# A change to a kernel

A Trainium2 kernel in Tile. Each change is traced through the code before it is run; then its result is given, and at the end why.

## The inputs

From the reference program:

~~~python
D_MODEL = 1024
BATCH = 1
SEQ = 512
DEPTH = 2
DEC_BATCH = 1
DEC_SEQ = 32
PAST_LEN = 256
CHUNK = 64
N_EVEN = (DEPTH + 1) // 2
N_ODD = DEPTH // 2
PLE_DIM = 256
RMS_EPS = 1e-6
A_WIDTH = 512
A_CONV = 3
B_WIDTH = 512
S5_GROUP = 16
S5_GROUPS = B_WIDTH // S5_GROUP
S5_STATE = 64
S5_BLOCK = 128
C_HEADS = 8
C_HEAD_DIM = 64
C_WIDTH = C_HEADS * C_HEAD_DIM
Q_BLOCK = 128
D_HEADS = 8
D_WIDTH = 512
D_HEAD_DIM = D_WIDTH // D_HEADS
GMLP_CHUNK = 128
D_FF = 2816
FFN_CONV = 3
EVEN_IN = 3 * A_WIDTH + B_WIDTH
ODD_IN = 3 * C_WIDTH + C_HEADS + 2 * D_WIDTH
MASK_VALUE = -1e30
kernel_name = "hybrid_streaming_encoder_step"
_first_inputs = setup_inputs
_narrow_inputs = setup_inputs
~~~

The reference program's inputs, by name, type and shape:

~~~text
x_prompt: float32 [1, 512, 1024]
x_sample: float32 [1, 32, 1024]
p_prompt: float32 [2, 1, 512, 256]
p_sample: float32 [2, 1, 32, 256]
cache_conv_a: float32 [1, 1, 2, 512]
state_ssm_re: float32 [1, 1, 32, 64]
state_ssm_im: float32 [1, 1, 32, 64]
cache_k: float32 [1, 1, 256, 8, 64]
cache_v: float32 [1, 1, 256, 8, 64]
cache_logf: float32 [1, 1, 256, 8]
cache_ffn_conv: float32 [2, 1, 2, 5632]
g_mix_pre: float32 [2, 1024]
g_mix_post: float32 [2, 1024]
g_ffn_pre: float32 [2, 1024]
g_ffn_post: float32 [2, 1024]
w_even_in: float32 [1, 1024, 2048]
w_conv_a: float32 [1, 3, 512]
s5_a_re: float32 [1, 32, 64]
s5_a_im: float32 [1, 32, 64]
s5_log_dt: float32 [1, 32]
s5_b_re: float32 [1, 32, 64, 16]
s5_b_im: float32 [1, 32, 64, 16]
s5_c_re: float32 [1, 32, 16, 64]
s5_c_im: float32 [1, 32, 16, 64]
s5_d: float32 [1, 32, 16]
w_glu: float32 [1, 512, 512]
w_even_out: float32 [1, 1024, 1024]
w_odd_in: float32 [1, 1024, 2568]
b_forget: float32 [1, 8]
w_spatial: float32 [1, 8, 128, 128]
b_spatial: float32 [1, 8, 128]
g_gmlp_v: float32 [1, 512]
w_odd_out: float32 [1, 1024, 1024]
w_ffn_up: float32 [2, 1024, 5632]
w_ffn_conv: float32 [2, 3, 5632]
w_ffn_down: float32 [2, 2816, 1024]
w_ple: float32 [2, 256, 1024]
w_ple_gate: float32 [2, 1024, 1024]
~~~

## The kernel

This version passes the check below. Parts that the changes do not touch are left out, as marked.

~~~python
from contextlib import ExitStack
import numpy as np
import concourse.bass as bass
import concourse.tile as tile
from concourse import mybir
from concourse._compat import with_exitstack
F32 = mybir.dt.float32
F32R = mybir.dt.float32r
I32 = mybir.dt.int32
AF = mybir.ActivationFunctionType
OP = mybir.AluOpType
PSUM = bass.MemoryType.PSUM
D = 1024
SEQ = 512
DEC = 32
T = SEQ + 2 + DEC
S0 = SEQ + 2
HALVES = ((0, 256), (256, T - 256))
NUP = 44
NG = 22
FF_PARTS = ((0, 8), (8, 16), (16, 22))
M = 137
# ... lines 23 to 27 left out
PC = {}
# ... lines 29 to 39 left out
def units():
    u = [("w_even_in", i, 8) for i in range(16)]
    u += [("w_glu", i, 8) for i in range(2)]
    u += [("w_even_out", i, 8) for i in range(8)]
    for layer in range(2):
        for p, (a, b) in enumerate(FF_PARTS):
            u += [("w_up%d" % layer, i, 8) for i in range(2 * a, 2 * b)]
            u += [("w_down%d_%d" % (layer, p), i, b - a) for i in range(8)]
        u += [("w_ple%d" % layer, i, 8) for i in range(2)]
# ... lines 49 to 55 stand in the diff
    nc = tc.nc
    vec, act, pool_e, pe = nc.vector, nc.scalar, nc.gpsimd, nc.tensor
    const = ctx.enter_context(tc.tile_pool(name="const", bufs=1))
    main = ctx.enter_context(tc.tile_pool(name="main", bufs=1))
    small = ctx.enter_context(tc.tile_pool(name="small", bufs=2))
# ... lines 61 to 79 stand in the diff
    ucur = [0]
    def take(n):
        i = ucur[0]
        ucur[0] += n
        return list(range(i, i + n))
    def mm_job(ps, u, ks, xh, xl, c0, n, k0=0):
        wh, wl = loaded[u]
        last = len(ks) - 1
        for i, k in enumerate(ks):
            h_ = xh[:, k, c0:c0 + n]
# ... lines 90 to 108 stand in the diff
            mm_job(ps, us[i], range(K), xh, xl, off, w)
            consume(half, i, ps[:, :w])
            if i == n - 1 and after[half] is not None:
                after[half]()
    prm = const.tile([128, NPRM], F32, tag="prm", name="prm")
    nc.sync.dma_start(prm, A["prm"])
    cst = const.tile([128, NCST], F32, tag="cst", name="cst")
    nc.gpsimd.dma_start(cst, A["cst"])
    ident = cst[:, 0:128]
    mask_p = cst[:, 128:256]
    mask_s = cst[:, 256:288]
    ones = const.tile([128, 1], F32, tag="ones", name="ones")
    vec.memset(ones, 1.0)
    mhalf = const.tile([128, 4], F32, tag="mhalf", name="mhalf")
    vec.memset(mhalf, -0.5)
    zero = const.tile([128, 8], F32, tag="zero", name="zero")
    vec.memset(zero, 0.0)
# ... lines 126 to 133 stand in the diff
    def new_h():
        return main.tile([128, 8, T], F32, tag="h", name="h")
    def src_x(half):
        return Xh, Xl, HALVES[half][0]
    class Stat:
        def __init__(self, half):
            self.half, self.ss = half, None
        def add(self, src, scale=None):
            w = HALVES[self.half][1]
            first = self.ss is None
            t = small.tile([128, T - 256], F32, tag="ss%d" % self.half if first else "sq", name="sq",
                           bufs=1 if first else 2)
            act.activation(t[:, :w], src, AF.Square)
            if first:
# ... lines 148 to 165 stand in the diff
            rB = small.tile([128, T - 256], F32, tag="rB%d" % self.half, name="rB")
            act.activation(rB[:, :w], rp[:, :w], AF.Copy)
            return rB[:, :w]
    def split_x(k, c0, n, src, g=None):
        xh_, xl_ = Xh[:, k, c0:c0 + n], Xl[:, k, c0:c0 + n]
        act.activation(xh_, src, AF.Copy, scale=1.0 if g is None else g)
        if g is None:
            vec.tensor_tensor(xl_, src, xh_, op=OP.subtract)
        else:
            vec.scalar_tensor_tensor(xl_, src, g, xh_, op0=OP.mult, op1=OP.subtract)
    def residual(half, h, y, gpost, rB, gnext, want_stat):
# ... lines 177 to 183 stand in the diff
        if want_stat:
# ... lines 185 to 210 stand in the diff
        def conv_w(tap, ct):
            return P("conv_f", (layer * 3 + tap) * NUP + ct)
        st = [Stat(0), Stat(1)]
        for p, (f0, f1) in enumerate(FF_PARTS):
            gt = [[ff.tile([128, 8, w], F32R, tag="g%d%s" % (half, s), name="g%s" % s, bufs=1)
                   for s in "hl"] for half, (_, w) in enumerate(HALVES)]
            def c_up(half, i, ps, f0=f0, gt=gt):
                w = HALVES[half][1]
                f, kind = f0 + i // 2, i % 2
# ... lines 220 to 232 stand in the diff
                vec.scalar_tensor_tensor(t, U[:, 1:1 + w], conv_w(1, ct), t, op0=OP.mult, op1=OP.add)
                vec.scalar_tensor_tensor(t, U[:, 0:w], conv_w(0, ct), t, op0=OP.mult, op1=OP.add)
                if half == 1:
                    fo = fout[:, layer, ct].rearrange("p (a b) -> p a b", a=2)
                    pool_e.tensor_copy(fo[:, 0], U[:, 256:258])
                    pool_e.tensor_copy(fo[:, 1], U[:, w:w + 2])
                if kind == 0:
                    act.activation(t, t, AF.Gelu_apprx_tanh)
                    cg[half][f] = t
                else:
                    g = cg[half].pop(f)
                    vec.tensor_tensor(g, g, t, op=OP.mult)
# ... lines 245 to 254 stand in the diff
                    vec.tensor_tensor(yk, yk, ps, op=OP.add)
                if p == len(FF_PARTS) - 1:
# ... lines 257 to 267 stand in the diff
            nc.sync.dma_start(dbg["h_ffn%d" % layer], h)
        praw = ff.tile([128, 2, T], F32, tag="g0l", name="praw", bufs=1)
        nc.sync.dma_start(praw, A["p"][layer])
        phl = ff.tile([128, 2, 2, T], F32R, tag="g1l", name="phl", bufs=1)
        ph, pl = phl[:, 0], phl[:, 1]
        act.activation(ph, praw, AF.Copy)
        vec.tensor_tensor(pl, praw, ph, op=OP.subtract)
        us = take(2)
        prefetch(us[1])
        emb = []
        for half, (c0, w) in enumerate(HALVES):
# ... lines 279 to 284 left out
        st = [Stat(0), Stat(1)]
        def c_gate(half, j, ps):
            c0, w = HALVES[half]
            hk = h[:, j, c0:c0 + w]
# ... lines 289 to 292 left out
            vec.tensor_tensor(hk, hk, t, op=OP.add)
            if next_g is None:
                nc.sync.dma_start(A["o_y"][:, j, c0:c0 + w], hk)
            else:
                st[half].add(hk)
        res = [None, None]
        def a_gate(half):
            def f():
                if next_g is None:
                    return
# ... lines 303 to 320 stand in the diff
        rB = [None, None]
        rB2 = [None, None]
        for half, (c0, w) in enumerate(HALVES):
            for k in range(8):
# ... lines 325 to 331 stand in the diff
        UUh = main.tile([128, 2, 16 * M], F32, tag="h", name="UUh")
        UU = UUh[:, 0].rearrange("p (f j m) -> p f j m", f=4, j=4)
        U4 = UUh[:, 1].rearrange("p (q m) -> p q m", q=16)
        pool_e.memset(UU[:, :, :, 128:129], 0.0)
        def c_u(half, f, ps):
            r = rB[half].rearrange("p (m j) -> p m j", j=2)
            if half == 0:
                vec.tensor_tensor(UU[:, f, :, 0:64].rearrange("p j m -> p m j"),
                                  ps.rearrange("p (m j) -> p m j", j=4),
                                  rB[0].rearrange("p (m j) -> p m j", j=4), op=OP.mult)
# ... lines 342 to 357 left out
        def ts(a, s1, op0, s2=None, op1=None, out=None):
# ... lines 359 to 390 left out
        p2 = float(np.float32(np.pi - p1).view(np.int32) & ~0xFFF)
        p2 = float(np.int32(p2).view(np.float32))
# ... lines 393 to 398 left out
        tt(q, q, OP.mult, out=q)
        sg = ts(q, -2.0, OP.mult, 1.0, OP.add, out=q)
        r2 = tt(ph, ph, OP.mult)
# ... lines 402 to 406 left out
        sv(sn, 1.0, ph, OP.add, OP.mult, out=sn)
        tt(sn, sg, OP.mult, out=sn)
        sv(cs, 1.0, sg, OP.add, OP.mult, out=cs)
        pw = s5.tile([128, 5, 2, 16], F32, tag="pw", name="pw")
        tt(mag, cs, OP.mult, out=pw[:, 1, 0])
        tt(mag, sn, OP.mult, out=pw[:, 1, 1])
# ... lines 413 to 426 left out
        e4 = (new(), new())
# ... lines 428 to 435 left out
        tt(den, d2, OP.add, out=den)
# ... lines 437 to 439 left out
        tt(fr, d2, OP.add, out=fr)
        tt(fr, den, OP.mult, out=fr)
        fi = tt(pw[:, 1, 1], ar, OP.mult)
# ... lines 443 to 470 stand in the diff
        seg = s5.tile([128, M], F32, tag="seg", name="seg")
# ... lines 472 to 486 stand in the diff
            t = pt([128, 2, 16, 16], "bt")
            vec.tensor_tensor(t[:, 0], raw[:, 0], bq(fr), op=OP.mult)
            vec.tensor_tensor(t[:, 1], raw[:, 1], bq(fi), op=OP.mult)
            vec.tensor_tensor(bb[:, 0], t[:, 0], t[:, 1], op=OP.subtract)
            vec.tensor_tensor(t[:, 0], raw[:, 1], bq(fr), op=OP.mult)
            vec.tensor_tensor(t[:, 1], raw[:, 0], bq(fi), op=OP.mult)
            vec.tensor_tensor(bb[:, 1], t[:, 0], t[:, 1], op=OP.add)
            act.activation(bb[:, 2], bb[:, 1], AF.Copy, scale=-1.0)
            act.activation(bb[:, 3], bb[:, 0], AF.Copy)
            act.activation(raw[:, 0], raw[:, 2], AF.Copy)
            act.activation(raw[:, 1], raw[:, 3], AF.Copy, scale=-1.0)
            act.activation(raw[:, 3], raw[:, 2], AF.Copy, scale=-1.0)
            act.activation(raw[:, 2], raw[:, 1], AF.Copy)
        def prep_c(tau):
            if tau == 0:
                for g in range(2):
# ... lines 503 to 519 stand in the diff
            for j in range(3):
                t = [s5.tile([128, 2, 4, 16], F32, tag="gt", name="gt", bufs=2) for _ in range(2)]
                for i in range(2):
                    p_ = pw[:, 3 - j, i, q0:q0 + 4][:, None, :, None].to_broadcast([128, 2, 4, 16])
                    vec.tensor_tensor(t[i], bb[:, 2 * i:2 * i + 2, q0:q0 + 4], p_, op=OP.mult)
                for g in range(2):
                    s = slice(g * 64, g * 64 + 64)
                    vec.tensor_tensor(G[s, :, :, j, g * 16:g * 16 + 16], t[0][s], t[1][s], op=OP.add)
# ... lines 528 to 585 left out
        def back(s):
            q0 = 2 * s
            sp = SP.pop(s)
            ps = aux.tile([128, 512], F32, tag="y", name="yp", bufs=1)
            for i in range(2):
                o = ps[:, i * M:i * M + M]
                for r in range(2):
                    pe.matmul(o, Cm[:, r, q0 + i, 1:5].rearrange("p t c -> p (t c)"), sp[:, r, i, 0:M],
                              start=(r == 0), stop=False)
# ... lines 595 to 601 stand in the diff
        for ch in range(4):
            prep_g(ch)
        def shuffle(back_):
            for blk in range(4):
                for j in range(4):
                    a = UU[blk * 32:blk * 32 + 32, :, j, :]
# ... lines 608 to 614 stand in the diff
        def c_a(half, i, ps):
            c0, w = HALVES[half]
            f, kind = i // 3, i % 3
            if kind == 0:
                gct[half] = small.tile([128, T - 256], F32, tag="gc%d" % half, name="gct", bufs=1)
                vec.tensor_tensor(gct[half][:, :w], ps, rB2[half], op=OP.mult)
            elif kind == 1:
                if half == 0:
                    XCs[f] = s5.tile([128, T + 2], F32, tag="XC", name="XC", bufs=2)
                XC = XCs[f]
                vec.tensor_tensor(XC[:, 2 + c0:2 + c0 + w], ps, gct[half][:, :w], op=OP.mult)
                if half == 0:
                    pool_e.memset(XC[:, 0:2], 0.0)
                else:
                    o, _ = PC["hist_a"]
                    pool_e.tensor_copy(XC[:, S0:S0 + 2], prm[:, o + f:o + 8:4])
                    pool_e.tensor_copy(co[:, f, 0:2], XC[:, SEQ:SEQ + 2])
                    pool_e.tensor_copy(co[:, f, 2:4], XC[:, T:T + 2])
            else:
                XC = XCs[f]
                yv = ya[:, f, c0:c0 + w]
                vec.tensor_tensor(yv, ps, rB[half], op=OP.mult)
                t = small.tile([128, T - 256], F32, tag="sq", name="t", bufs=2)
                t = t[:, :w]
                act.activation(t, XC[:, 2 + c0:2 + c0 + w], AF.Copy, scale=P("conv_a", 8 + f))
                vec.scalar_tensor_tensor(t, XC[:, 1 + c0:1 + c0 + w], P("conv_a", 4 + f), t,
                                         op0=OP.mult, op1=OP.add)
                vec.scalar_tensor_tensor(t, XC[:, c0:c0 + w], P("conv_a", f), t,
                                         op0=OP.mult, op1=OP.add)
                vec.tensor_tensor(yv, yv, t, op=OP.mult)
        def a_a(half):
            def f():
                c0, w = HALVES[half]
                for k in range(4):
                    split_x(k, c0, w, ya[:, k, c0:c0 + w])
            return f
        def each(n):
            if n % 2 == 1 and 3 <= n < 19:
# ... lines 653 to 659 stand in the diff
        GG = [s5.tile([128, 4, 4 * M], F32R, tag="E", name="GG", bufs=2) for _ in range(2)]
        Uf = UUh[:, 0].rearrange("p (f x) -> p f x", f=4)
        for f in range(4):
            act.activation(GG[0][:, f], Uf[:, f], AF.Copy)
            vec.tensor_tensor(GG[1][:, f], Uf[:, f], GG[0][:, f], op=OP.subtract)
        z = zero.rearrange("p (a b) -> p a b", a=4)
        act.activation(Xh[:, 4:8, SEQ:S0], z, AF.Copy)
        act.activation(Xl[:, 4:8, SEQ:S0], z, AF.Copy)
        us = take(2)
        prefetch(us[1])
        for jh in range(2):
            for o in range(4):
                ps = mm.tile([128, 512], F32, tag="mm", name="ps")
                mm_job(ps, us[o // 2], range(4), GG[0], GG[1], jh * 2 * M, 2 * M, k0=4 * (o % 2))
                t = small.tile([128, 2 * M], F32, tag="sq", name="t", bufs=2)
                act.activation(t, ps[:, 0:2 * M], AF.Tanh, scale=0.5)
                vec.scalar_tensor_tensor(t, t, 1.0, Uf[:, o, jh * 2 * M:(jh + 1) * 2 * M],
                                         op0=OP.add, op1=OP.mult)
                tv = t.rearrange("p (j m) -> p j m", j=2)
                for a, b, m0, m1 in ((0, SEQ, 0, 128), (S0, T, SS0, M)):
                    xh_ = Xh[:, 4 + o, a:b].rearrange("p (m j) -> p j m", j=4)[:, 2 * jh:2 * jh + 2]
                    xl_ = Xl[:, 4 + o, a:b].rearrange("p (m j) -> p j m", j=4)[:, 2 * jh:2 * jh + 2]
# ... lines 682 to 690 stand in the diff
            return aux.tile([128, 512], F32, tag="sc", name="sc", bufs=2)
        kT, qT, vT, VD, uT = [at.tile([128, 4, T], F32, tag=n, name=n) for n in ("kT", "qT", "vT", "VD", "uT")]
        VT = at.tile([128, 4, 512], F32, tag="VT", name="VT")
        VS = at.tile([32, 2, 512], F32, tag="VS", name="VS")
        kS = at.tile([128, 4, 288], F32, tag="kS", name="kS")
        vC = at.tile([128, 2, 512], F32, tag="vC", name="vC")
        ws = at.tile([128, 8, 128], F32, tag="ws", name="ws")
        bs = at.tile([128, 4, 128], F32, tag="bs", name="bs")
        F = at.tile([8, 2, SEQ], F32, tag="F", name="F")
# ... lines 700 to 710 left out
        pool_e.affine_select(ws, ws, pattern=[[0, 8], [1, 128]], compare_op=OP.is_ge, fill=0.0, base=0,
                             channel_multiplier=-1)
        lf = at.tile([8, T], F32, tag="lf", name="lf")
        st = [Stat(0), Stat(1)]
        def c_in(half, i, ps):
# ... lines 716 to 724 left out
            vec.scalar_tensor_tensor(o, ps, 0.125 if dst is qT else 1.0, rB[half], op0=OP.mult, op1=OP.mult)
            if dst is kT and half == 1:
                pool_e.tensor_copy(kS[:, j, 256:288], kT[:, j, S0:T])
            if i == 3 and half == 1:
                nc.sync.dma_start(A["o_k"], kT)
            if i == 12 and half == 1:
                nc.sync.dma_start(A["o_v"], vT)
                to_tokens(vT, VT, VS[:, 0])
# ... lines 733 to 739 stand in the diff
                    if half == 1:
                        nc.sync.dma_start(A["o_gv"], VD[:, :, S0:T])
        def to_tokens(src, dst, dst_s):
            for b in range(5):
                a, n = (b * 128, 128) if b < 4 else (S0, DEC)
                ps = sc()
                for i in range(4):
                    pe.transpose(ps[:n, i * 128:i * 128 + 128], src[:, i, a:a + n], ident)
                act.activation(dst[:, b] if b < 4 else dst_s, ps[:n], AF.Copy)
        def forget():
            x = lf[:, :]
            a, b = [at.tile([8, T], F32, tag="pT", name="ab", bufs=2) for _ in range(2)]
# ... lines 752 to 777 left out
        def softmax(S, n):
# ... lines 779 to 781 left out
            act.activation(S[:, :n], S[:, :n], AF.Exp, bias=mx[:, 1:2], accum_out=mx[:, 2:3])
            vec.reciprocal(mx[:, 3:4], mx[:, 2:3])
            dg = at.tile([128, 128], F32, tag="dg", name="dg", bufs=2)
            vec.tensor_scalar(dg, ident, mx[:, 3:4], None, op0=OP.mult)
            return dg
        Gb = {}
        av = {}
        def attend(i, b):
            n = (b + 1) * 128
            for hh in range(2):
                h_ = 2 * i + hh
                s = slice(hh * 64, hh * 64 + 64)
                if b == 0:
                    ps = sc()
                    pe.matmul(ps, ident[0:8, h_:h_ + 1].to_broadcast([8, 128]), F[:, 1], start=True, stop=True)
                    Gb[h_] = at.tile([128, SEQ], F32, tag="Gb", name="Gb", bufs=3)
                    act.activation(Gb[h_], ps, AF.Copy)
                ps = sc()
                pe.matmul(ps[:, :n], qT[s, i, b * 128:n], kT[s, i, 0:n], start=True, stop=True)
                S = at.tile([128, SEQ], F32, tag="S", name="S", bufs=3)
                vec.scalar_tensor_tensor(S[:, :n], Gb[h_][:, :n], fq[:, b, h_:h_ + 1], ps[:, :n],
                                         op0=OP.add, op1=OP.add)
                vec.tensor_tensor(S[:, b * 128:n], S[:, b * 128:n], mask_p, op=OP.add)
                dg = softmax(S, n)
                pp = aux.tile([128, 512], F32, tag="pp", name="pp", bufs=1)
                for k in range(b + 1):
# ... lines 808 to 820 stand in the diff
                ps = sc()
                pe.matmul(ps[:, 0:288], sel[:, g], Fs[:, 1], start=True, stop=True)
                G_ = at.tile([128, SEQ], F32, tag="Gb", name="Gb", bufs=3)
                act.activation(G_[:, 0:288], ps[:, 0:288], AF.Copy)
                ps = sc()
                for r in range(4):
                    i, hh = divmod(4 * g + r, 2)
                    s = slice(hh * 64, hh * 64 + 64)
                    pe.matmul(ps[32 * r:32 * r + 32, 0:288], qT[s, i, S0:T], kS[s, i], start=True, stop=True,
                              tile_position=(hh * 64, 32 * r))
                S = at.tile([128, SEQ], F32, tag="S", name="S", bufs=3)
# ... lines 832 to 835 left out
                pp = aux.tile([128, 512], F32, tag="pp", name="pp", bufs=1)
                for k, n in ((0, 128), (1, 128), (2, 32)):
                    pe.matmul(pp[:n, k * 128:k * 128 + 128], S[:, k * 128:k * 128 + n], dg, start=True, stop=True)
                pT = at.tile([128, SEQ], F32, tag="pT", name="pT", bufs=2)
                act.activation(pT[:, 0:256], pp[:, 0:256], AF.Copy)
                act.activation(pT[0:32, 256:384], pp[0:32, 256:384], AF.Copy)
                if g == 0:
                    av_ = aux.tile([128, 512], F32, tag="av", name="av", bufs=1)
                for r in range(4):
                    h_ = 4 * g + r
                    i, hh = divmod(h_, 2)
                    for k in range(3):
                        n = 128 if k < 2 else 32
                        v_ = vC[:, k] if k < 2 else VS[:, 0]
                        pe.matmul(av_[hh * 64:hh * 64 + 64, i * 32:i * 32 + 32], v_[:, h_ * 64:h_ * 64 + 64],
# ... lines 851 to 915 stand in the diff
    pad = np.zeros((2, D), np.float32)
    def feat(x):
        return np.ascontiguousarray(x.T.reshape(-1, 128, x.shape[0]).transpose(1, 0, 2))
    A["x"] = feat(np.concatenate([f["x_prompt"][0], pad, f["x_sample"][0]]))
    A["p"] = np.stack([feat(np.concatenate([f["p_prompt"][l, 0], pad[:, :256], f["p_sample"][l, 0]]))
                       for l in range(2)])
    def blocks(w, cols=None):
        K, N = w.shape
        b = w.reshape(K // 128, 128, N // 128, 128).transpose(2, 1, 0, 3)
        return np.ascontiguousarray(b if cols is None else b[cols])
    def quads(w):
        b = blocks(w)
        n, _, k, _ = b.shape
# ... lines 929 to 997 left out
def host_results(o):
# ... lines 999 to 1003 left out
    ff = o["o_ffn"].transpose(1, 3, 2, 0).reshape(2, 1, 4, 2 * NG * 128)
# ... lines 1005 to 1016 left out
    A = {n: nc.dram_tensor("in_" + n, a.shape, F32, kind="ExternalInput").ap() for n, a in H.items()}
    for n, shape in OUTS.items():
        A[n] = nc.dram_tensor("out_" + n, shape, F32, kind="ExternalOutput").ap()
# ... lines 1020 to 1024 left out
~~~

## The check

Each version is built for the chip and then run in the instruction-level simulator with its race detector on. The run must end, and the outputs must be finite and agree with the reference within bounds. A version can fail by a data race, a semaphore race, a deadlock, NaN or inf, wrong values, a read of memory that it has not written, or a refusal by the build. The simulator fills memory that was never written with NaN and refuses most reads of bytes that still belong to an earlier tile. Tile gives a tile its slot at its first write; tiles of one tag take their slots in the order in which the code first writes them, while other ready work may be reordered; a deadlock over slots is found when the kernel is built.

## Change 1, to the kernel above

~~~diff
--- before.py
+++ after.py
@@ -49,7 +49,7 @@
         u += [("w_gate%d" % layer, i, 8) for i in range(8)]
         if layer == 0:
             u += [("w_odd_in", i, 8) for i in range(21)]
-            u += [("w_odd_out", i, 8) for i in range(8)]
+            u += [("w_odd_out", i, 8) for _ in range(2) for i in range(8)]
     return u
 @with_exitstack
 def trunk_kernel(ctx: ExitStack, tc: tile.TileContext, A: dict, dbg=None):
@@ -61,19 +61,21 @@
     mm = ctx.enter_context(tc.tile_pool(name="mm", bufs=4, space=PSUM))
     ulist = units()
     loaded = []
-    wsc = {}
-    def wscope(stack, name, n, bufs, raws):
-        wsc["pool"] = stack.enter_context(tc.tile_pool(name=name, bufs=bufs))
-        wsc["raws"], wsc["end"] = raws, len(loaded) + n
-        wsc["ahead"] = 2 if bufs > 5 else 1
+    wmain = ctx.enter_context(tc.tile_pool(name="wmain", bufs=4))
+    wsc = {"extra": None, "n": 0, "end": 0}
+    def wscope(n, extra=None):
+        wsc["extra"], wsc["n"], wsc["end"] = extra, 0, wsc["end"] + n
     def prefetch(i):
-        wpool = wsc["pool"]
         while len(loaded) <= min(i, wsc["end"] - 1):
+            n, ex = wsc["n"], wsc["extra"]
+            wsc["n"] += 1
+            wp = ex if ex is not None and n // 4 % 2 else wmain
+            rp, rb = (ex, 1) if ex is not None and n % 3 == 2 else (wmain, 2)
             name, idx, K = ulist[len(loaded)]
-            raw = wpool.tile([128, 8, 128], F32, tag="raw", name="raw", bufs=wsc["raws"])
+            raw = rp.tile([128, 8, 128], F32, tag="raw", name="raw", bufs=rb)
             nc.sync.dma_start(raw[:, :K], A[name][idx])
-            wh = wpool.tile([128, 8, 128], F32R, tag="wh", name="wh")
-            wl = wpool.tile([128, 8, 128], F32R, tag="wl", name="wl")
+            wh = wp.tile([128, 8, 128], F32R, tag="wh", name="wh", bufs=4)
+            wl = wp.tile([128, 8, 128], F32R, tag="wl", name="wl", bufs=4)
             act.activation(wh[:, :K], raw[:, :K], AF.Copy)
             vec.tensor_tensor(wl[:, :K], raw[:, :K], wh[:, :K], op=OP.subtract)
             loaded.append((wh, wl))
@@ -90,19 +92,22 @@
             pe.matmul(ps[:, :n], wh[:, k0 + i, :], h_, start=(i == 0), stop=False)
             pe.matmul(ps[:, :n], wh[:, k0 + i, :], xl[:, k, c0:c0 + n], start=False, stop=False)
             pe.matmul(ps[:, :n], wl[:, k0 + i, :], h_, start=False, stop=(i == last))
-    def phase(n, K, src, consume, delta=4, after=(None, None), each=None):
+    def phase(n, K, src, consume, delta=4, after=(None, None), each=None, halves=(0, 1), ahead=2):
         us = take(n)
-        seq = []
-        for i in range(n + delta):
-            if i < n:
-                seq.append((0, i))
-            if i >= delta:
-                seq.append((1, i - delta))
+        if len(halves) == 1:
+            seq = [(halves[0], i) for i in range(n)]
+        else:
+            seq = []
+            for i in range(n + delta):
+                if i < n:
+                    seq.append((0, i))
+                if i >= delta:
+                    seq.append((1, i - delta))
         for m_, (half, i) in enumerate(seq):
             if each is not None:
                 each(m_)
-            if half == 0:
-                prefetch(us[i] + wsc["ahead"])
+            if half == halves[0]:
+                prefetch(us[i] + ahead)
             c0, w = HALVES[half]
             ps = mm.tile([128, 512], F32, tag="mm", name="ps")
             xh, xl, off = src(half)
@@ -126,8 +131,9 @@
     def P(name, j=0, n=1):
         o, _ = PC[name]
         return prm[:, o + j:o + j + n]
-    hcs = const.tile([128, 2, NUP, 4], F32, tag="hcs", name="hcs")
-    nc.gpsimd.dma_start(hcs[:, :, :, 2:4], A["cache_ffn"])
+    hca = const.tile([128, NUP, 2], F32, tag="hca", name="hca")
+    hcs = const.tile([128, 2, NUP, 2], F32, tag="hcs", name="hcs")
+    nc.gpsimd.dma_start(hcs, A["cache_ffn"])
     fout = const.tile([128, 2, NUP, 4], F32, tag="fout", name="fout")
     Xh = main.tile([128, 8, T], F32R, tag="xh", name="Xh")
     Xl = main.tile([128, 8, T], F32R, tag="xl", name="Xl")
@@ -148,18 +154,18 @@
                 self.ss = t
             else:
                 vec.tensor_tensor(self.ss[:, :w], self.ss[:, :w], t[:, :w], op=OP.add)
-        def fin(self, nfeat, aux, tag):
+        def fin(self, nfeat, alloc):
             w = HALVES[self.half][1]
             starts = (0, 128) if self.half == 0 else (0, 128, w - 128)
             nb = len(starts)
-            pc = aux.tile([128, 512], F32, tag=tag, name="pc")
+            pc = alloc()
             for b, s in enumerate(starts):
                 pe.matmul(pc[:, b:b + 1], self.ss[:, s:s + 128], ones, start=True, stop=True)
             mc = small.tile([128, 4], F32, tag="mc", name="mc")
             vec.tensor_scalar(mc[:, :nb], pc[:, :nb], 1.0 / nfeat, EPS, op0=OP.mult, op1=OP.add)
             rc = small.tile([128, 4], F32, tag="rc", name="rc")
             pool_e.tensor_tensor(rc[:, :nb], mc[:, :nb], mhalf[:, :nb], op=OP.pow)
-            rp = aux.tile([128, 512], F32, tag=tag, name="rp")
+            rp = alloc()
             for b, s in enumerate(starts):
                 pe.matmul(rp[:, s:s + 128], rc[:, b:b + 1].to_broadcast([128, 128]), ident,
                           start=True, stop=True)
@@ -177,7 +183,7 @@
         c0, w = HALVES[half]
         st = Stat(half)
         for k in range(8):
-            yk, hk = y[:, k, c0:c0 + w], h[:, k, c0:c0 + w]
+            yk, hk = y[:, k], h[:, k, c0:c0 + w]
             vec.scalar_tensor_tensor(yk, yk, P(gpost[0], gpost[1] * 8 + k), rB, op0=OP.mult, op1=OP.mult)
             vec.tensor_tensor(hk, hk, yk, op=OP.add)
             split_x(k, c0, w, hk, None if gnext is None else P(gnext[0], gnext[1] * 8 + k))
@@ -185,26 +191,35 @@
             for k in range(8):
                 st.add(h[:, k, c0:c0 + w])
         return st
-    def tail(layer, h, out_name, next_g):
-        fs = ExitStack()
-        wscope(fs, "wf%d" % layer, 18 + NUP + 24, 7, 3)
-        ff = fs.enter_context(tc.tile_pool(name="ff%d" % layer, bufs=2))
-        aux = fs.enter_context(tc.tile_pool(name="fa%d" % layer, bufs=2, space=PSUM))
-        y = ff.tile([128, 8, T], F32, tag="y", name="y", bufs=1)
-        rB = [None, None]
+    def out_proj(layer, h, y, alloc, rB, halves, each=None):
         st = [Stat(0), Stat(1)]
         def c_out(half, j, ps):
-            c0, w = HALVES[half]
-            yk = y[:, j, c0:c0 + w]
-            act.activation(yk, ps, AF.Copy)
+            act.activation(y[half][:, j], ps, AF.Copy)
             st[half].add(ps)
         def a_out(half):
             def f():
-                r = st[half].fin(D, aux, "st")
-                s2 = residual(half, h, y, ("g_mix_post", layer), r, ("g_ffn_pre", layer), True)
-                rB[half] = s2.fin(D, aux, "st")
+                r = st[half].fin(D, alloc)
+                s2 = residual(half, h, y[half], ("g_mix_post", layer), r, ("g_ffn_pre", layer), True)
+                rB[half] = s2.fin(D, alloc)
             return f
-        phase(8, 8, src_x, c_out, after=(a_out(0), a_out(1)))
+        phase(8, 8, src_x, c_out, delta=6, after=(a_out(0), a_out(1)), halves=halves, each=each)
+    def tail(layer, h, rB, halves, next_g):
+        fs = ExitStack()
+        ff = fs.enter_context(tc.tile_pool(name="ff%d" % layer, bufs=2))
+        wscope(8 + 2 * NG + 24 + 10, fs.enter_context(tc.tile_pool(name="wf%d" % layer, bufs=4)))
+        aux = fs.enter_context(tc.tile_pool(name="fa%d" % layer, bufs=2, space=PSUM))
+        def alloc():
+            return aux.tile([128, 512], F32, tag="st", name="st")
+        prefetch(ucur[0] + 2)
+        if h is None:
+            h = new_h()
+            for c0, w in HALVES:
+                nc.sync.dma_start(h[:, :, c0:c0 + w], A["x"][:, :, c0:c0 + w])
+        def new_y():
+            return [ff.tile([128, 8, w], F32, tag="y%d" % i, name="y", bufs=1)
+                    for i, (_, w) in enumerate(HALVES)]
+        out_proj(layer, h, new_y(), alloc, rB, halves)
+        y = new_y()
         if dbg is not None and "h_mix%d" % layer in dbg:
             nc.sync.dma_start(dbg["h_mix%d" % layer], h)
         cg = [{}, {}]
@@ -220,13 +235,13 @@
                 ct = f + NG * kind
                 U = ff.tile([128, T - 254], F32, tag="U", name="U", bufs=3)
                 vec.tensor_tensor(U[:, 2:2 + w], ps, rB[half], op=OP.mult)
-                hist = hcs[:, layer, ct]
+                hist = hca[:, ct]
                 if half == 0:
                     pool_e.memset(U[:, 0:2], 0.0)
-                    pool_e.tensor_copy(hist[:, 0:2], U[:, 256:258])
+                    pool_e.tensor_copy(hist, U[:, 256:258])
                 else:
-                    pool_e.tensor_copy(U[:, 0:2], hist[:, 0:2])
-                    pool_e.tensor_copy(U[:, 258:260], hist[:, 2:4])
+                    pool_e.tensor_copy(U[:, 0:2], hist)
+                    pool_e.tensor_copy(U[:, 258:260], hcs[:, layer, ct])
                 t = ff.tile([128, T - 256], F32, tag="ct%d" % kind, name="t", bufs=2)
                 t = t[:, :w]
                 act.activation(t, U[:, 2:2 + w], AF.Copy, scale=conv_w(2, ct))
@@ -245,10 +260,9 @@
                     gh, gl = gt[half]
                     act.activation(gh[:, f - f0], g, AF.Copy)
                     vec.tensor_tensor(gl[:, f - f0], g, gh[:, f - f0], op=OP.subtract)
-            phase(2 * (f1 - f0), 8, src_x, c_up)
+            phase(2 * (f1 - f0), 8, src_x, c_up, delta=6)
             def c_down(half, j, ps, p=p):
-                c0, w = HALVES[half]
-                yk = y[:, j, c0:c0 + w]
+                yk = y[half][:, j]
                 if p == 0:
                     act.activation(yk, ps, AF.Copy)
                 else:
@@ -257,11 +271,11 @@
                     st[half].add(yk)
             def a_down(half):
                 def f():
-                    r = st[half].fin(D, aux, "st")
-                    residual(half, h, y, ("g_ffn_post", layer), r, None, False)
+                    r = st[half].fin(D, alloc)
+                    residual(half, h, y[half], ("g_ffn_post", layer), r, None, False)
                 return f
             last = p == len(FF_PARTS) - 1
-            phase(8, f1 - f0, lambda half, gt=gt: (gt[half][0], gt[half][1], 0), c_down,
+            phase(8, f1 - f0, lambda half, gt=gt: (gt[half][0], gt[half][1], 0), c_down, delta=6,
                   after=(a_down(0), a_down(1)) if last else (None, None))
         nc.sync.dma_start(A["o_ffn"][:, layer], fout[:, layer])
         if dbg is not None and "h_ffn%d" % layer in dbg:
@@ -303,18 +317,25 @@
                 c0, w = HALVES[half]
                 for k in range(8):
                     split_x(k, c0, w, h[:, k, c0:c0 + w], P(next_g[0], next_g[1] * 8 + k))
-                res[half] = st[half].fin(D, aux, "st")
+                res[half] = st[half].fin(D, alloc)
             return f
-        phase(8, 8, src_x, c_gate, after=(a_gate(0), a_gate(1)))
+        phase(8, 8, src_x, c_gate, delta=6, after=(a_gate(0), a_gate(1)))
         if dbg is not None and "h_out%d" % layer in dbg:
             nc.sync.dma_start(dbg["h_out%d" % layer], h)
         fs.close()
-        return res
+        return h, res
     def mixer_even(h):
         ms = ExitStack()
-        wscope(ms, "wm0", 18, 4, 2)
+        wscope(18)
         s5 = ms.enter_context(tc.tile_pool(name="s5", bufs=1))
         aux = ms.enter_context(tc.tile_pool(name="s5p", bufs=1, space=PSUM))
+        def alloc():
+            return aux.tile([128, 512], F32, tag="st", name="st")
+        Ec = s5.tile([128, 16, M], F32, tag="E", name="Ec", bufs=2)
+        Es = s5.tile([128, 16, M], F32, tag="E", name="Es", bufs=2)
+        Bm = s5.tile([128, 2, 16, 128], F32, tag="Bm", name="Bm")
+        Cm = s5.tile([128, 2, 16, 5, 32], F32, tag="Cm", name="Cm")
+        Tm = s5.tile([128, 16, 128], F32, tag="Tm", name="Tm")
         def pt(shape, name):
             return s5.tile(shape, F32, tag="pt", name=name, bufs=4)
         st = [Stat(0), Stat(1)]
@@ -325,7 +346,7 @@
                 split_x(k, c0, w, h[:, k, c0:c0 + w], P("g_mix_pre", k))
             for k in range(8):
                 st[half].add(h[:, k, c0:c0 + w])
-            rB[half] = st[half].fin(D, aux, "st")
+            rB[half] = st[half].fin(D, alloc)
             t = s5.tile([128, T - 256], F32, tag="rs%d" % half, name="rB2")
             act.activation(t[:, :w], rB[half], AF.Square)
             rB2[half] = t[:, :w]
@@ -443,28 +464,30 @@
         tt(zr, ai, OP.mult, out=d2)
         tt(fi, d2, OP.subtract, out=fi)
         tt(fi, den, OP.mult, out=fi)
-        Ec = s5.tile([128, 16, M], F32, tag="E", name="Ec", bufs=2)
-        Es = s5.tile([128, 16, M], F32, tag="E", name="Es", bufs=2)
-        pool_e.tensor_copy(Ec[:, :, 0], e4[0])
-        pool_e.tensor_copy(Es[:, :, 0], e4[1])
+        pool_e.memset(Cm, 0.0)
+        pool_e.memset(Tm, 0.0)
+        ya = s5.tile([128, 4, T], F32, tag="ya", name="ya")
+        et = ya.rearrange("p f t -> p (f t)")[:, 0:2048].rearrange("p (a q m) -> p a q m", a=2, q=16)
+        vec.tensor_copy(Ec[:, :, 0], e4[0])
+        vec.tensor_copy(Es[:, :, 0], e4[1])
         for b in range(7):
             k = 1 << b
-            t = [pt([128, 16, 64], "et") for _ in range(2)]
-            a0, a1 = t[0][:, :, :k], t[1][:, :, :k]
-            n0, n1 = t[0][:, :, 0], t[1][:, :, 0]
+            en = vec if b < 6 else pool_e
+            a0, a1 = et[:, 0, :, :k], et[:, 1, :, :k]
+            n0, n1 = et[:, 0, :, 0], et[:, 1, :, 0]
             x0, x1 = Ec[:, :, k - 1], Es[:, :, k - 1]
-            pool_e.tensor_tensor(n0, x0, x0, op=OP.mult)
-            pool_e.tensor_tensor(n1, x1, x1, op=OP.mult)
-            pool_e.tensor_tensor(n0, n0, n1, op=OP.add)
-            pool_e.tensor_scalar(n0, n0, -0.5, 1.5, op0=OP.mult, op1=OP.add)
-            pool_e.tensor_tensor(x0, x0, n0, op=OP.mult)
-            pool_e.tensor_tensor(x1, x1, n0, op=OP.mult)
+            vec.tensor_tensor(n0, x0, x0, op=OP.mult)
+            vec.tensor_tensor(n1, x1, x1, op=OP.mult)
+            vec.tensor_tensor(n0, n0, n1, op=OP.add)
+            vec.tensor_scalar(n0, n0, -0.5, 1.5, op0=OP.mult, op1=OP.add)
+            vec.tensor_tensor(x0, x0, n0, op=OP.mult)
+            vec.tensor_tensor(x1, x1, n0, op=OP.mult)
             fc = Ec[:, :, k - 1:k].to_broadcast([128, 16, k])
             fs_ = Es[:, :, k - 1:k].to_broadcast([128, 16, k])
             for o, x, y, op in ((Ec, Ec, Es, OP.subtract), (Es, Es, Ec, OP.add)):
-                pool_e.tensor_tensor(a0, x[:, :, 0:k], fc, op=OP.mult)
-                pool_e.tensor_tensor(a1, y[:, :, 0:k], fs_, op=OP.mult)
-                pool_e.tensor_tensor(o[:, :, k:2 * k], a0, a1, op=op)
+                en.tensor_tensor(a0, x[:, :, 0:k], fc, op=OP.mult)
+                en.tensor_tensor(a1, y[:, :, 0:k], fs_, op=OP.mult)
+                en.tensor_tensor(o[:, :, k:2 * k], a0, a1, op=op)
         for o, v in ((Ec, 1.0), (Es, 0.0)):
             pool_e.memset(o[:, :, 128:129], v)
             pool_e.tensor_copy(o[:, :, SS0:M], o[:, :, 0:8])
@@ -472,15 +495,10 @@
         vec.memset(seg, 1.0)
         vec.memset(seg[:, 0:1], 0.0)
         vec.memset(seg[:, 128:129], 0.0)
-        Bm = s5.tile([128, 2, 16, 128], F32, tag="Bm", name="Bm")
-        Cm = s5.tile([128, 2, 16, 5, 32], F32, tag="Cm", name="Cm")
-        Tm = s5.tile([128, 16, 128], F32, tag="Tm", name="Tm")
         bc = UUh[:, 1]
         raw = bc[:, 0:1024].rearrange("p (a q c) -> p a q c", a=4, q=16)
         bb = bc[:, 1024:2048].rearrange("p (a q c) -> p a q c", a=4, q=16)
         nc.gpsimd.dma_start(raw, A["s5_bc"])
-        pool_e.memset(Cm, 0.0)
-        pool_e.memset(Tm, 0.0)
         def bq(v, *shape):
             return v[:, :, None].to_broadcast([128, 16, 16])
         def prep_b():
@@ -503,17 +521,18 @@
                     act.activation(Cm[g * 64:g * 64 + 64, :, :, 0, g * 16:g * 16 + 16],
                                    raw[g * 64:g * 64 + 64, 0:2], AF.Copy)
                 return
-            t = [pt([128, 2, 16, 16], "ct") for _ in range(2)]
+            t = [s5.tile([128, 2, 16, 16], F32, tag="XC", name="ct", bufs=2) for _ in range(2)]
             for i in range(2):
                 p_ = pw[:, tau, i][:, None, :, None].to_broadcast([128, 2, 16, 16])
-                vec.tensor_tensor(t[i], raw[:, 2 * i:2 * i + 2], p_, op=OP.mult)
+                pool_e.tensor_tensor(t[i], raw[:, 2 * i:2 * i + 2], p_, op=OP.mult)
             for g in range(2):
                 s = slice(g * 64, g * 64 + 64)
-                vec.tensor_tensor(Cm[s, :, :, tau, g * 16:g * 16 + 16], t[0][s], t[1][s], op=OP.add)
+                pool_e.tensor_tensor(Cm[s, :, :, tau, g * 16:g * 16 + 16], t[0][s], t[1][s], op=OP.add)
         def prep_g(ch):
             q0 = 4 * ch
             G = pt([128, 2, 4, 4, 32], "G")
-            pool_e.memset(G, 0.0)
+            act.activation(G.rearrange("p a b c d -> p (a b c d)"),
+                           zero[:, 0:1].to_broadcast([128, 1024]), AF.Copy)
             for g in range(2):
                 s = slice(g * 64, g * 64 + 64)
                 act.activation(G[s, :, :, 3, g * 16:g * 16 + 16], bb[s, 0:2, q0:q0 + 4], AF.Copy)
@@ -595,7 +614,7 @@
                 pe.matmul(o, Tm[:, q0 + i], U4[:, q0 + i], start=False, stop=True)
             act.activation(U4[:, q0:q0 + 2].rearrange("p q m -> p (q m)"), ps[:, 0:2 * M],
                            AF.Gelu_apprx_tanh)
-        phase(4, 8, src_x, c_u, delta=2)
+        phase(4, 8, src_x, c_u, delta=2, ahead=1)
         prep_b()
         for tau in range(5):
             prep_c(tau)
@@ -608,7 +627,6 @@
                     b = U4[j * 32:j * 32 + 32].rearrange("p (f b) m -> p f b m", b=4)[:, :, blk, :]
                     nc.sync.dma_start(a if back_ else b, b if back_ else a)
         shuffle(False)
-        ya = s5.tile([128, 4, T], F32, tag="ya", name="ya")
         XCs = {}
         co = s5.tile([128, 4, 4], F32, tag="co", name="co")
         gct = [None, None]
@@ -653,7 +671,7 @@
                 front((n - 3) // 2)
             if n % 2 == 1 and 7 <= n < 23:
                 back((n - 7) // 2)
-        phase(12, 8, src_x, c_a, delta=2, after=(a_a(0), a_a(1)), each=each)
+        phase(12, 8, src_x, c_a, delta=2, after=(a_a(0), a_a(1)), each=each, ahead=1)
         nc.sync.dma_start(A["o_conva"], co)
         nc.sync.dma_start(A["o_ssm"], so)
         shuffle(True)
@@ -682,9 +700,9 @@
                     act.activation(xh_, tv[:, :, m0:m1], AF.Copy, scale=0.5)
                     vec.scalar_tensor_tensor(xl_, tv[:, :, m0:m1], 0.5, xh_, op0=OP.mult, op1=OP.subtract)
         ms.close()
-    def mixer_odd(rB):
+    def mixer_odd(h, rB):
         ms = ExitStack()
-        wscope(ms, "wm1", 21, 4, 2)
+        wscope(29)
         at = ms.enter_context(tc.tile_pool(name="at", bufs=1))
         aux = ms.enter_context(tc.tile_pool(name="atp", bufs=1, space=PSUM))
         def sc():
@@ -733,7 +751,7 @@
             if dst is VD:
                 st[half].add(o)
                 if j == 3:
-                    r = st[half].fin(512, aux, "av")
+                    r = st[half].fin(512, sc)
                     for k in range(4):
                         o = VD[:, k, c0:c0 + w]
                         vec.scalar_tensor_tensor(o, o, P("g_gmlp", k), r, op0=OP.mult, op1=OP.mult)
@@ -808,13 +826,15 @@
                     pe.matmul(pp[:, k * 128:k * 128 + 128], S[:, k * 128:k * 128 + 128], dg, start=True, stop=True)
                 pT = at.tile([128, SEQ], F32, tag="pT", name="pT", bufs=2)
                 act.activation(pT[:, :n], pp[:, :n], AF.Copy)
-                if b == 0 and hh == 0:
+                hb = b // 2
+                if b % 2 == 0 and hh == 0:
                     av[i] = aux.tile([128, 512], F32, tag="av", name="av", bufs=1)
+                o = (b % 2) * 128
                 for k in range(b + 1):
-                    pe.matmul(av[i][s, b * 128:n], VT[:, k, h_ * 64:h_ * 64 + 64], pT[:, k * 128:k * 128 + 128],
+                    pe.matmul(av[i][s, o:o + 128], VT[:, k, h_ * 64:h_ * 64 + 64], pT[:, k * 128:k * 128 + 128],
                               start=(k == 0), stop=(k == b), tile_position=(0, hh * 64))
-            if b == 3:
-                act.activation(qT[:, i, 0:SEQ], av.pop(i), AF.Copy)
+            if b % 2 == 1:
+                act.activation(qT[:, i, hb * 256:hb * 256 + 256], av.pop(i)[:, 0:256], AF.Copy)
         def attend_s():
             av_ = None
             for g in range(2):
@@ -851,65 +871,71 @@
                                   pT[:n, k * 128 + 32 * r:k * 128 + 32 * r + 32],
                                   start=(k == 0), stop=(k == 2), tile_position=(0, hh * 64))
             act.activation(qT[:, :, S0:T], av_[:, 0:128].rearrange("p (i q) -> p i q", i=4), AF.Copy)
-        def gmlp():
-            VN = at.tile([128, 4, 512], F32, tag="vT", name="VN")
-            to_tokens(VD, VN, VS[:, 1])
-            for i in range(4):
-                ps = sc()
-                p2 = aux.tile([128, 512], F32, tag="pp", name="pp", bufs=1)
-                for hh in range(2):
-                    h_ = 2 * i + hh
-                    s = slice(hh * 64, hh * 64 + 64)
-                    d = slice(h_ * 64, h_ * 64 + 64)
-                    for c in range(4):
-                        pe.matmul(ps[s, c * 128:c * 128 + 128], VN[:, c, d], ws[:, h_], start=True, stop=True,
-                                  tile_position=(0, hh * 64))
-                    pe.matmul(p2[s, 0:32], VS[:, 1, d], ws[0:32, h_, 0:32], start=True, stop=True,
+        def gmlp(i, half):
+            ps = sc()
+            for hh in range(2):
+                h_ = 2 * i + hh
+                s = slice(hh * 64, hh * 64 + 64)
+                d = slice(h_ * 64, h_ * 64 + 64)
+                for c in range(2):
+                    pe.matmul(ps[s, c * 128:c * 128 + 128], VN[:, 2 * half + c, d], ws[:, h_],
+                              start=True, stop=True, tile_position=(0, hh * 64))
+                if half == 1:
+                    pe.matmul(ps[s, 256:288], VS[:, 1, d], ws[0:32, h_, 0:32], start=True, stop=True,
                               tile_position=(0, hh * 64))
-                t = at.tile([128, SEQ], F32, tag="S", name="t", bufs=3)
-                vec.tensor_tensor(t.rearrange("p (c t) -> p c t", c=4), ps.rearrange("p (c t) -> p c t", c=4),
-                                  bs[:, i][:, None, :].to_broadcast([128, 4, 128]), op=OP.add)
-                vec.tensor_tensor(uT[:, i, 0:SEQ], uT[:, i, 0:SEQ], t, op=OP.mult)
-                t = at.tile([128, SEQ], F32, tag="S", name="t", bufs=3)
-                vec.tensor_tensor(t[:, 0:32], p2[:, 0:32], bs[:, i, 0:32], op=OP.add)
-                vec.tensor_tensor(uT[:, i, S0:T], uT[:, i, S0:T], t[:, 0:32], op=OP.mult)
-        todo = [(attend, (i, b)) for i in range(4) for b in range(4)] + [(attend_s, ())]
+            t = at.tile([128, SEQ], F32, tag="S", name="t", bufs=3)
+            vec.tensor_tensor(t[:, 0:256].rearrange("p (c t) -> p c t", c=2),
+                              ps[:, 0:256].rearrange("p (c t) -> p c t", c=2),
+                              bs[:, i][:, None, :].to_broadcast([128, 2, 128]), op=OP.add)
+            u_ = uT[:, i, half * 256:half * 256 + 256]
+            vec.tensor_tensor(u_, u_, t[:, 0:256], op=OP.mult)
+            if half == 1:
+                vec.tensor_tensor(t[:, 256:288], ps[:, 256:288], bs[:, i, 0:32], op=OP.add)
+                vec.tensor_tensor(uT[:, i, S0:T], uT[:, i, S0:T], t[:, 256:288], op=OP.mult)
+        def split(half, k):
+            c0, w = HALVES[half]
+            src = qT if k < 4 else uT
+            split_x(k, c0, w, src[:, k % 4, c0:c0 + w])
+        todo = [(attend, (i, b)) for i in range(4) for b in range(2)]
         def each(n):
-            if n >= 28 and todo:
+            if n >= 27 and todo:
                 f, a = todo.pop(0)
                 f(*a)
-        phase(21, 8, src_x, c_in, delta=2, each=each)
-        while todo:
-            f, a = todo.pop(0)
+        phase(21, 8, src_x, c_in, delta=2, each=each, ahead=1)
+        for f, a in todo:
             f(*a)
-        gmlp()
-        for half, (c0, w) in enumerate(HALVES):
-            for k in range(4):
-                split_x(k, c0, w, qT[:, k, c0:c0 + w])
-            for k in range(4):
-                split_x(4 + k, c0, w, uT[:, k, c0:c0 + w])
+        VN = at.tile([128, 4, 512], F32, tag="vT", name="VN")
+        to_tokens(VD, VN, VS[:, 1])
+        for i in range(4):
+            gmlp(i, 0)
+        for k in range(8):
+            split(0, k)
+        todo = [(attend, (i, b)) for i in range(4) for b in (2, 3)] + [(attend_s, ())]
+        todo += [(gmlp, (i, 1)) for i in range(4)]
+        def each2(n):
+            for _ in range(2):
+                if todo:
+                    f, a = todo.pop(0)
+                    f(*a)
+        r2 = [None, None]
+        yA = at.tile([128, 8, 256], F32, tag="VD", name="yA")
+        out_proj(1, h, [yA, None], sc, r2, (0,), each=each2)
+        for f, a in todo:
+            f(*a)
+        for k in range(8):
+            split(1, k)
         ms.close()
+        return r2
     h = new_h()
     for half, (c0, w) in enumerate(HALVES):
         for k0 in (0, 4):
             nc.sync.dma_start(h[:, k0:k0 + 4, c0:c0 + w], A["x"][:, k0:k0 + 4, c0:c0 + w])
-    if dbg is not None and "tail_only" in dbg:
-        for half, (c0, w) in enumerate(HALVES):
-            for k in range(8):
-                split_x(k, c0, w, h[:, k, c0:c0 + w])
-        take(18)
-        wsc["end"] = 0
-        loaded.extend([None] * 18)
-        tail(0, h, "w_even_out", ("g_mix_pre", 1))
-        return
     mixer_even(h)
-    h = new_h()
-    nc.sync.dma_start(h, A["x"])
-    rB = tail(0, h, "w_even_out", ("g_mix_pre", 1))
+    h, rB = tail(0, None, [None, None], (0, 1), ("g_mix_pre", 1))
     if dbg is not None and "layer0" in dbg:
         return
-    mixer_odd(rB)
-    tail(1, h, "w_odd_out", None)
+    rB = mixer_odd(h, rB)
+    tail(1, h, rB, (1,), None)
 def host_arrays(inp):
     f = {k: np.asarray(v) for k, v in inp.items()}
     A = {}
~~~

### Trace

1. The diff, hunk by hunk.
 - `units()`: `w_odd_out` is listed twice (16 units).
 - `wscope`/`prefetch`: a permanent pool `wmain` (raw 2, wh 4, wl 4), plus an optional extra pool (raw 1, wh 4, wl 4).
 - `phase`: new `halves` and `ahead`.
 - `hcs` shrinks to 2 columns; new `hca` [128,44,2].
 - `Stat.fin` takes `alloc`.
 - `residual`/`out_proj`: `y` becomes one tile per half, with tags `y0`, `y1`.
 - `tail`: opens its own `h`; the FFN phases use delta=6; it returns `h, res`.
 - `mixer_even`: E, Bm, Cm, Tm and `ya` are declared earlier; scratch `et` lies inside `ya`; prep work moves between Vector, Pool and Scalar; `ct` uses tag `XC`.
 - `mixer_odd`: `wscope(29)`; `fin(512, sc)`; `av` is split per pair of blocks; `gmlp(i, half)`; two todo lists; start at `n >= 27`; `yA` in tag `VD`; the half 0 output projection runs inside the mixer.
 - Driver: `tail` and `mixer_odd` calls change.

2. Unit counts. Even scope: 16+2 = 18. Tail scope: 8+44+24+10 = 86. Odd scope: 21+8 = 29. Total: 18+86+29+86 = 219. The list gives 16+2+8, then 44+24+10, then 21+16, then 78: 26+78+37+78 = 219. The second copy of `w_odd_out` serves `tail(1)` with half 1. The counts agree.

3. Weight slots at delta=6. At (0,i), `prefetch(us[i] + ahead)` loads unit i+2. The split `n // 4 % 2` gives 8 slots, so unit i+2 follows unit i-6. The last reader of unit i-6 is (1,i-6), written just after (0,i). Does that form a cycle? The matmuls of (0,i) and (1,i-6) need units loaded earlier and an `mm` bank, and neither needs unit i+2. The write of unit i+2 can wait while ready work passes it. This costs overlap only. With delta=2 and ahead=1 the live units are i-2..i+1, which is 4 against 4 slots.

4. The convolution tiles at delta=6. Parity is kept, so (0,6) and (1,0) each hold one `ct0` tile and release it at (0,7) and (1,1). Two live against `bufs=2` fits. `hca[:, ct]` is written at (0,i) and read at (1,i), and the next part uses other `ct` values. The cached part `hcs[:, layer, ct]` comes from the DMA of `cache_ffn`. Closed.

5. Even mixer. `et` takes 2048 of the 4*546 = 2184 elements of `ya`. The largest use is b=6, with k=64, which fits m=64. `Ec[:, :, k:2*k]` ends at 128 < 137. The `ct` tile has 512 elements in an `XC` slot of 548. `G` holds 2*4*4*32 = 1024, matching the flattened write from `zero`, which is set by memset. Pool's new operands are all SBUF. `Cm` and `Tm` are cleared before the prep writes. Nothing fails here.

6. Space. In the odd scope, `wmain` is 10*4096 = 40960 bytes, equal to the old 4*2+2 tiles. In the tail the weights go from 17 to 19 tiles, +8192 bytes; the small constants give back 352. The whole tail total needs NPRM, NCST and the tags of omitted lines, so it cannot be formed.

7. PSUM. The odd mixer has mm 4, sc 2, pp 1, av 1 = 8 banks. `fin` with `sc` takes `pc`, reads it, then takes `rp`. `gmlp` half 1 uses columns 0..287 of one bank. `av` now closes after each odd b, with columns 0..255, and `attend(i,0)` and `attend(i,1)` are adjacent in the todo list. Closed.

8. Tag reuse in the odd mixer. `VN` takes `vT`, whose printed readers end with `to_tokens(vT, ...)` and the output DMA. `yA` needs 8192 bytes in the 8736-byte `VD` slot; the last read of `VD` is `to_tokens(VD, VN, VS[:, 1])`, before `yA` is written. Both close.

9. Start of attention. In `phase(21, ..., delta=2)` the sequence is (0,0), (0,1), (0,2), (1,0), and so on, so (1,i-2) stands at position 2i-1. Step (1,12) is i=14, position 27. `each(m_)` runs before that position's `mm_job` and `consume`. The old `n >= 28` came after it; the new `n >= 27` calls `attend(0, 0)` first. Its matmul reads `VT[:, k, h_ * 64:h_ * 64 + 64]` with k=0. The printed write of `VT` is `to_tokens(vT, VT, VS[:, 0])` under `i == 12 and half == 1`, that is, in the consume of position 27. In code order the read therefore precedes the write. Lines 700 to 710 are not visible, but no printed line writes `VT` earlier. This is a real fault: an unwritten read, or a read of a tile that gets no slot until a write ordered after it.

10. Lifetime of `Gb`. `attend` creates it only with `if b == 0:`, by `Gb[h_] = at.tile([128, SEQ], F32, tag="Gb", name="Gb", bufs=3)`, and reads it for every b through `Gb[h_][:, :n]`. No hunk touches these lines.
 - Old order: (0,0),(0,1),(0,2),(0,3),(1,0). Only heads 2i and 2i+1 were live, 2 of 3 slots.
 - New first list: (0,0),(0,1),(1,0),(1,1),(2,0),(2,1),(3,0),(3,1).
 - New second list: (0,2),(0,3),(1,2),(1,3) and so on, then `attend_s`.

 Trip (0,0) gives slots to heads 0 and 1. Trip (1,0), hh=0 gives the third slot to head 2. Trip (1,0), hh=1 needs a slot for head 3. Head 0 is last read in (0,3), which `each2` or the drain issues later, and head 1 likewise. Head 2 is last read in (1,3). Eight tiles must be live in three slots.

11. Can reordering save it, by running (0,2) and (0,3) ahead of head 3's write? Each `attend` half also writes a tile of tag `S` (`bufs=3`), and tiles of one tag are first written in code order. The `S` tile of (1,0), hh=1 is written by the `scalar_tensor_tensor` that reads `Gb[3]`. The `S` tiles of (0,2) and (0,3) come later in that order. So the circle is: `Gb[3]` waits for head 0's release, which waits for the `S` write in (0,3), which waits behind the `S` write of (1,0), hh=1, which reads `Gb[3]`. No schedule breaks it.

12. Remaining places. `attend_s` takes two more `Gb` tiles after these. `split(0, k)` reads `qT` columns 0..255, written by hb=0, and `split(1, k)` follows the drain. The half 0 projection writes `Xh` and `Xl` columns 0..255, apart from half 1. These hold.

13. Weighing. The slot circle of steps 10 and 11 is certain on every schedule and is met while the kernel is built, before the simulator could see the early `VT` read of step 9. If the builder objects to the early read while the code is recorded, that would come first. The forecast is a deadlock over slots at build, in tag `Gb`, with an unwritten read as the second candidate.

Verdict before the run: it deadlocks (chance of passing: 2 in 100).

### Result

The version deadlocked.

~~~text
DeadlockException: Deadlock detected!
Tile Gb_9713 (needed by I-9714, InstActivation from kernel.py::816) is waiting for a slot of tag 'Gb' (without tag= or offset=, a tile's tag is its name) of pool 'at' (bufs=3); all of that tag's slots are held by Gb_9517, Gb_9539, Gb_9691.
Tile sc_9760 (needed by I-9761, InstMatmult from kernel.py::818) is waiting for a slot of tag 'sc' (without tag= or offset=, a tile's tag is its name) of pool 'atp' (bufs=2); all of that tag's slots are held by sc_9711, sc_9715.
Tile wh_10779 (needed by I-10781, InstActivation from kernel.py::79) is waiting for a slot of tag 'wh' (without tag= or offset=, a tile's tag is its name) of pool 'wmain' (bufs=4); all of that tag's slots are held by wh_10244, wh_10524, wh_10530, wh_10654.
Tile raw_11027 (needed by I-11028, InstDMACopy from kernel.py::76) is waiting for a slot of tag 'raw' (without tag= or offset=, a tile's tag is its name) of pool 'wmain' (bufs=2); all of that tag's slots are held by raw_10777, raw_10902.
If the tiles on a line above must be live at the same time, raise bufs= for their tag or give some of them another tag.
  line 1046, in kernel: with tile.TileContext(nc) as tc:
~~~

## Trying a fix

Steps 10 and 11 found it: Gb_9517, Gb_9539 and Gb_9691 are heads 0, 1, 2, and Gb_9713 is head 3; the other waits follow. Rebuilding `Gb` per block pair needs no space. Step 9's early `VT` read at `n >= 27` needs mending too.

~~~diff
--- before.py
+++ after.py
@@ -810,5 +810,5 @@
                 h_ = 2 * i + hh
                 s = slice(hh * 64, hh * 64 + 64)
-                if b == 0:
+                if b % 2 == 0:
                     ps = sc()
                     pe.matmul(ps, ident[0:8, h_:h_ + 1].to_broadcast([8, 128]), F[:, 1], start=True, stop=True)
@@ -899,5 +899,5 @@
         todo = [(attend, (i, b)) for i in range(4) for b in range(2)]
         def each(n):
-            if n >= 27 and todo:
+            if n >= 28 and todo:
                 f, a = todo.pop(0)
                 f(*a)
~~~

Each `Gb` tile now ends with its pair of blocks, so two are live in three slots, as in the old order. Starting at 28 puts the `VT` write of position 27 first, and 14 positions remain for 8 calls. `F` is read later than before; no printed line reuses its tag. No bytes or banks are added. The uncomputed tail space total and faults hidden behind the deadlock are the remaining risk. Chance of passing: 83 in 100.

The patched version passed the check.

The build now orders `Gb`, and the check passes; the patched version was not run on a chip. The patch cures the slot fault. It costs a second build of `Gb` per head and gives up the start at position 27. No run tested `n >= 28` alone, so that hunk rests on step 9's reading of the code. The message names no heads; the four `Gb` names are matched to heads 0 to 3 by the code order of the first writes in `attend` on the printed lines.

## Why change 1 failed

The rule that decides is the slot behaviour: a tile keeps its slot until its last use, and tiles of one tag are first written in code order. Before the change all four b of one i ran together, so two heads were live in three slots.

The second rule concerns `VT`: `each(m_)` runs before the `consume` of its own position, so a call that reads what that `consume` writes can start only at the next position. The old `n >= 28` gave that.

On a chip. The build stops while the instructions are being ordered, so no program exists and nothing reaches a chip.

The trace in hindsight. The forecast was right. Step 10 decided it, and step 11 closed the way out through the code order of tag `S`. The message also shows a wait at tag `sc`, for a later score matmul of `attend`, which step 11 did not name. The counts of steps 2, 7 and 9 and the space of `et` in step 5 hold when recounted.

Step 9's early `VT` read is a second fault on the printed lines, resting on left-out lines writing no `VT`. The message does not mention it, and no run had it without the slot fault. Step 13 left open whether the builder would object to that read first; the message shown is the deadlock. Step 6 left the tail's space open. The patched version adds no tag, slot or size and was built, so the space suffices.

To carry over. When a change splits a loop so that some uses of a cached tile move to a later pass, count how many tiles of its tag are live between the passes and compare with `bufs`. Also check that a start threshold moved one step earlier still follows the write of what it reads.
